# A change to a kernel

A Trainium2 kernel in Tile. Each change is traced through the code before it is run; then its result is given, and at the end why.

## The inputs

From the reference program:

~~~python
D_MODEL = 1024
BATCH = 1
SEQ = 512
DEPTH = 2
MIX_WIDTH = 2 * D_MODEL
HEAD_DIM = 64
BLOCK = 128
SWA_HEADS = (MIX_WIDTH // 4) // HEAD_DIM
SWA_KV_HEADS = SWA_HEADS // 4
SWA_WINDOW = 128
FOX_HEADS = (MIX_WIDTH // 4) // HEAD_DIM
SSM_HEAD_DIM = 64
SSM_HEADS = (MIX_WIDTH // 2) // SSM_HEAD_DIM
SSM_GROUPS = 2
SSM_STATE = 128
SSM_CONV = 4
SSM_CHUNK = 128
MEM_TOKENS = 256
MEM_HEADS = 4
MEM_HEAD_DIM = D_MODEL // MEM_HEADS
ROPE_THETA = 10000.0
EPS = 1e-6
NEG_INF = -1e30
SWA_W = SWA_HEADS * HEAD_DIM
SWA_KV_W = SWA_KV_HEADS * HEAD_DIM
FOX_W = FOX_HEADS * HEAD_DIM
SSM_W = SSM_HEADS * SSM_HEAD_DIM
SSM_BC_W = SSM_GROUPS * SSM_STATE
SSM_CONV_W = SSM_W + 2 * SSM_BC_W
IN_SPLITS = (SWA_W, SWA_KV_W, SWA_KV_W, SWA_W,
             FOX_W, FOX_W, FOX_W, FOX_HEADS, FOX_W,
             SSM_W, SSM_CONV_W, SSM_HEADS)
IN_W = SWA_W + 2 * SWA_KV_W + SWA_W + 4 * FOX_W + FOX_HEADS + SSM_W + SSM_CONV_W + SSM_HEADS
GRID_W = 64
CTX_LEN = 256
NA_HEADS = 6
def setup_inputs(seed=0):
    out = dict(first_inputs(seed))
    for name, value in second_inputs(seed + 1).items():
        if name != "x":
            out[name + "_2"] = value
    return out
def setup_inputs(seed=0):
    import zlib
    import numpy as np
    out = dict(_drawn_inputs(seed))
    spreads = {}
    factors = {'swa_sinks': 8.0,
     'ssm_norm_w': 2.934,
     'norm_xq_w': 8.0,
     'norm_mem_w': 8.0,
     'ctx_2': 2.879,
     'na_q_norm_2': 8.0,
     'na_k_norm_2': 8.0,
     'na_rpb_2': 6.704,
     'hg_norm_2': 2.961}
    for name, (base, spread) in spreads.items():
        noise = np.random.default_rng([zlib.crc32(name.encode()), seed]).standard_normal(out[name].shape)
        drawn = base * np.exp(spread * noise) if base else spread * noise
        out[name] = jnp.asarray(drawn.astype(out[name].dtype))
    for name, factor in factors.items():
        out[name] = (out[name] * factor).astype(out[name].dtype)
    return out
~~~

## The kernel

This version passes the check below. Parts that the changes do not touch are left out, as marked.

~~~python
import math
from contextlib import ExitStack, contextmanager
import numpy as np
import concourse.bass as bass
import concourse.tile as tile
from concourse import mybir
F32 = mybir.dt.float32
F32R = mybir.dt.float32r
BF = mybir.dt.bfloat16
I32 = mybir.dt.int32
U32 = mybir.dt.uint32
U8 = mybir.dt.uint8
AF = mybir.ActivationFunctionType
OP = mybir.AluOpType
AX = mybir.AxisListType
PSUM = bass.MemoryType.PSUM
P = 128
D = 1024
T = 512
KT = D // P
DEPTH = 2
NEG = -1.0e30
BIG = 1.0e37
EPS = 1e-6
O_QA, O_KA, O_VA, O_GA = 0, 512, 640, 768
O_QB, O_KB, O_VB, O_FB, O_GB = 1280, 1792, 2304, 2816, 2824
O_Z, O_XBC, O_DT = 3336, 4360, 5896
PAIR = [h for j in range(4) for h in (j, 4 + j)]
def _pieces(w, nf=1):
    k, n = w.shape
    c = nf * P
    return np.ascontiguousarray(w.reshape(k // P, P, n // c, c).transpose(2, 1, 0, 3).reshape(n // c, P, -1))
def _cols(v):
    return np.ascontiguousarray(v.reshape(-1, P).T)
def _bc(v):
    return np.ascontiguousarray(np.broadcast_to(v.reshape(1, -1), (P, v.size)))
def _heads(base, order, hd=64):
    return np.concatenate([np.arange(base + h * hd, base + (h + 1) * hd) for h in order])
def _const1():
    i = np.arange(P)
    f = np.float32
    pos = np.arange(T, dtype=f)
    inv = (1.0 / (f(10000.0) ** (np.arange(0, 64, 2, dtype=f) / f(64)))).astype(f)
    ang = (pos[:, None] * inv[None, :]).astype(f)
    cos = np.cos(ang.astype(np.float64)).astype(f).T
    sin = np.sin(ang.astype(np.float64)).astype(f).T
    c = {}
    c["up"] = (i[:, None] <= i[None, :]).astype(f)
    c["ls"] = (i[:, None] > i[None, :]).astype(f)
    prev = np.where(i[None, :] > i[:, None], 0, NEG).astype(f)
    cur = np.where(i[None, :] <= i[:, None], 0, NEG).astype(f)
    b = {"band0": np.concatenate([np.full_like(cur, NEG), cur, prev, cur], 1),
         "band": np.concatenate([prev, cur, prev, cur], 1), "caus": cur, "idb": np.eye(P, dtype=f)}
    c["causT"] = np.where(i[None, :] >= i[:, None], 0, NEG).astype(f)
    c["sgn"] = np.tile(np.concatenate([-np.ones(8), np.ones(16)]).astype(f)[None], (P, 1))
    sel = np.zeros((P, 24), f)
    for p in range(3):
        for h in range(24):
            sel[p * 24 + h, h] = 1
    b["sel"] = sel
    rope = np.concatenate([np.tile(cos, (4, 1)), np.tile(np.concatenate([-sin, sin], 0), (2, 1))], 1)
    return c, b, np.ascontiguousarray(rope)
def _pack(c):
    off, o = {}, 0
    for k, v in c.items():
        off[k] = (o, v.shape[1])
        o += v.shape[1]
    return np.ascontiguousarray(np.concatenate(list(c.values()), 1)), off
def _layout(inp):
    g = {k: np.asarray(v) for k, v in inp.items()}
    A = {}
    A["x"] = g["x"][0]
    A["mem"] = g["mem"][0]
    c, b, rope = _const1()
    A["constb"], boff = _pack(b)
    A["rope1"] = rope
    xbc = O_XBC
    ftiles = np.concatenate([
        np.arange(O_VA, O_VA + 128), np.arange(O_VB, O_VB + 512),
        np.arange(O_KA, O_KA + 128), _heads(O_QA, PAIR), _heads(O_GA, PAIR),
        np.arange(O_KB, O_KB + 512), np.arange(O_QB, O_QB + 512), np.arange(O_GB, O_GB + 512),
        np.arange(xbc + 1024, xbc + 1536), np.arange(xbc, xbc + 1024), np.arange(O_Z, O_Z + 1024),
    ])
    ncols = np.concatenate([np.arange(O_FB, O_FB + 8), np.arange(O_DT, O_DT + 16)])
    vec, vec2, c2 = {}, {}, {}
    _layout2(g, A, vec2, c2)
    c2["id"] = np.eye(P, dtype=np.float32)
    A["flip"] = np.ascontiguousarray(np.kron(np.eye(2), np.eye(64)[::-1]).astype(np.float32))
    A["const1"], coff = _pack(c)
    A["const2"], coff2 = _pack(c2)
    for l in range(DEPTH):
        w = g["w_in"][l]
        A[f"w_f{l}"] = _pieces(w[:, ftiles])
        w24 = np.concatenate([w[:, ncols], np.zeros((D, 8), w.dtype)], 1)
        A[f"w_s{l}"] = np.ascontiguousarray(w24.reshape(KT, P, 32).transpose(1, 0, 2).reshape(P, -1))
        wo = g["w_out"][l]
        wo = np.concatenate([wo[_heads(0, PAIR)], wo[512:]], 0)
        for n, (r0, r1, nf) in enumerate(((0, 512, 2), (512, 1024, 2), (1024, 2048, 1))):
            A[f"w_o{l}{n}"] = _pieces(wo[r0:r1], nf)
        for m in ("mq", "mk", "mv", "mo"):
# ... lines 101 to 111 left out
        vec[f"dsk{l}"] = np.ascontiguousarray(np.repeat(g["d_skip"][l], 64).reshape(8, P).T)
    vec["fnw"] = vec2["fnw2"] = _cols(g["final_norm_w"])
    A["vec1"], voff = _pack(vec)
    A["vec2"], voff2 = _pack(vec2)
    off = [{k: (n, *v) for k, v in d.items()} for n, d in
           (("const1", coff), ("const2", coff2), ("vec1", voff), ("vec2", voff2))]
    off = {k: v for d in off for k, v in d.items()}
    return A, off, boff
NACOL = np.arange(64)
NA_WS = np.clip(NACOL - 8, 0, 48)
NA_KS = [0, 8, 24, 32]
LV = (1, 2, 4, 8, 16)
NAORD = np.concatenate([np.arange(16), np.arange(32, 48), np.arange(16, 32), np.arange(48, 64)])
def _const2():
    f = np.float32
    i = np.arange(P)
    t = np.arange(T)
    inv = (f(10000.0) ** (-np.arange(16, dtype=f) / f(16))).astype(f)
    ar = ((t // 64).astype(f)[:, None] * inv).astype(f).astype(np.float64)
    ac = ((t % 64).astype(f)[:, None] * inv).astype(f).astype(np.float64)
    cos = np.concatenate([np.cos(ar), np.cos(ac)] * 4, 1).astype(f).T
    sin = np.concatenate([-np.sin(ar), -np.sin(ac), np.sin(ar), np.sin(ac)] * 2, 1).astype(f).T
    mask = np.zeros((P, 4, 32, 8), f)
    for j in range(4):
# ... lines 136 to 138 left out
        mask[:, j] = np.where(np.repeat(ok, 8, 0)[:, :, None], 0, NEG)
    d = {"ind2": (i[:, None] // 64 == np.arange(2)[None]).astype(f)}
    s, u = np.arange(P)[:, None] % 32, np.arange(32)[None]
    ms = []
# ... lines 143 to 148 left out
def _rpb(r):
    ci, ri = np.arange(P) // 8, np.arange(P) % 8
    u, rk = np.arange(48), np.arange(8)
    dr = rk[None, None, :] - ri[:, None, None] + 7
    dc = np.clip(u[None, :, None] - 16 - ci[:, None, None] + 15, 0, 30)
    return np.ascontiguousarray(r[:, dr, dc].transpose(1, 0, 2, 3).reshape(P, 6 * 384))
def _layout2(g, A, vec, cst):
# ... lines 156 to 163 left out
    for l in range(DEPTH):
# ... lines 165 to 176 left out
        wr = np.concatenate([g["w_router_2"][l], np.zeros((D, 16), w.dtype)], 1)
        A[f"wr{l}"] = np.ascontiguousarray(wr.reshape(KT, P, 32).transpose(1, 0, 2).reshape(P, -1))
        for nm, key in (("eg", "w_exp_gate_2"), ("eu", "w_exp_up_2")):
            A[f"{nm}{l}"] = np.ascontiguousarray(
# ... lines 181 to 186 left out
        for nm, key in (("q", "na_q_norm_2"), ("k", "na_k_norm_2")):
            vec[f"w{nm}{l}"] = np.ascontiguousarray(np.tile(g[key][l][NAORD], 2)[:, None])
        vec[f"hgn{l}"] = np.ascontiguousarray(np.tile(g["hg_norm_2"][l], 2)[:, None])
        vec[f"cw2{l}"] = np.ascontiguousarray(
            g["conv_w_2"][l].reshape(3, 2, P).transpose(2, 1, 0).reshape(P, 6))
EW = 11
FILL_NA = (0, 1) * 6
FILL_H = (1, (0, 1, 0, 1, 0, 1, 0), 1, 0)
def feat(x):
    return [x[:, k] for k in range(KT)]
class _K:
    def __init__(self, ctx, tc, A, off, boff):
        self.tc, self.nc, self.A = tc, tc.nc, A
        self.n = self.ns = 0
        self.off, self.boff = off, boff
        self.packs = {}
        self.queue, self.early, self.post = [], [], []
        self.side, self.due = iter(()), 0
        e = ctx.enter_context
        self.pools = {"one": e(tc.tile_pool(name="p_one", bufs=1)),
                      "y": e(tc.tile_pool(name="p_y", bufs=8, reuse_waits="tile"))}
        self.ps = e(tc.tile_pool(name="ps", bufs=1, space=PSUM))
        self.ps_bufs = {"g": 2, "s": 2, "t": 2, "o": 1, "a": 1}
    @contextmanager
    def scope(self, **bufs):
        self.ns += 1
        with ExitStack() as st:
            for nm, n in bufs.items():
                self.pools[nm] = st.enter_context(self.tc.tile_pool(name=f"p{self.ns}_{nm}", bufs=n, reuse_waits="tile"))
            yield
        for nm in bufs:
            del self.pools[nm]
    def nm(self, base="t"):
        self.n += 1
        return f"{base}_{self.n}"
    def tl(self, tag, shape, dt=F32):
        return self.pools[tag].tile(shape, dt, name=self.nm(tag), tag=tag)
    def one(self, name, shape, dt=F32):
        return self.pools["one"].tile(shape, dt, name=name, tag=name)
    def sm(self, name, shape, dt=F32):
        return self.pools["sm"].tile(shape, dt, name=self.nm(name), tag=name)
    def s1(self, name, shape, dt=F32):
        return self.pools["s1"].tile(shape, dt, name=self.nm(name), tag=name)
    def pt(self, tag, shape=None, dt=F32):
        return self.ps.tile(shape or [P, 512], dt, name=self.nm("ps" + tag), tag=tag, bufs=self.ps_bufs[tag])
    def pack(self, pool, *names):
        for n in names:
            t = self.pools[pool].tile([P, self.A[n].shape[1]], F32, name=n + "_sb", tag=n)
            self.nc.sync.dma_start(t, self.A[n])
            self.packs[n] = t
    def c(self, k):
        n, o, w = self.off[k]
        return self.packs[n][:, o:o + w]
    v = c
    def consts(self):
        nc = self.nc
        self.pack("one", "const2", "vec2")
        self.idf = self.c("id")
        self.onesf = self.one("onesf", [P, P])
        nc.vector.memset(self.onesf, 1.0)
    def consts1(self):
        self.pack("s1", "const1", "vec1")
        w = self.A["constb"].shape[1]
        cb = self.s1("cstb", [P, w], BF)
        self.nc.gpsimd.dma_start(cb, self.A["constb"])
        self.band0b, self.bandb, self.causb, self.idb, selb = (cb[:, o:o + n] for o, n in self.boff.values())
        self.selb = selb[:72]
    def rsqrt(self, ss, n, scale, out=None):
        a = self.s1("rq_a", [P, 36])[:, :n]
        self.nc.vector.tensor_scalar(a, ss, scale, EPS, OP.mult, OP.add)
        return self.newton(a, n, out)
    def newton(self, a, n, out=None):
        v = self.nc.vector
        yi = self.s1("rq_i", [P, 36], I32)[:, :n]
        v.tensor_scalar(yi, a.bitcast(I32), -0.5, 1597463007.0, OP.mult, OP.add)
        y = yi.bitcast(F32)
        h = self.s1("rq_h", [P, 36])[:, :n]
        v.tensor_scalar(h, a, -0.5, None, OP.mult)
        for it in range(3):
            t = self.s1("rq_t", [P, 36])[:, :n]
            v.tensor_tensor(t, y, y, OP.mult)
            v.tensor_tensor(t, t, h, OP.mult)
            y2 = out if (it == 2 and out is not None) else self.sm("rq_y", [P, 36])[:, :n]
            v.scalar_tensor_tensor(y2, t, 1.5, y, OP.add, OP.mult)
            y = y2
# ... lines 272 to 274 left out
        e = self.s1("sp_e", [P, 96])[:, :n]
        vec.scalar_tensor_tensor(e, u, -1.0, u, OP.mult, OP.max)
        act.activation(e, e, AF.Exp, scale=-1.0)
        s = self.s1("sp_s", [P, 96])[:, :n]
        vec.tensor_scalar(s, e, 2.0, None, OP.add)
        vec.reciprocal(s, s)
        vec.tensor_tensor(s, s, e, OP.mult)
        q = e
        vec.tensor_tensor(q, s, s, OP.mult)
        t = self.s1("sp_t", [P, 96])[:, :n]
        vec.tensor_scalar(t, q, 1.0 / 17, None, OP.mult)
        for d in (15, 13, 11, 9, 7, 5, 3):
            vec.scalar_tensor_tensor(t, t, 1.0 / d, q, OP.add, OP.mult)
        vec.scalar_tensor_tensor(t, t, 1.0, s, OP.add, OP.mult)
        vec.tensor_scalar(u, u, 0.0, None, OP.max)
        sp = self.s1("sp_o", [P, 96])[:, :n]
        vec.scalar_tensor_tensor(sp, t, 2.0, u, OP.mult, OP.add)
        return sp
    def to_feat(self, src, nt, dst, tag, ss=None):
        nc = self.nc
        xs = [[self.tl(tag, [P, 512]) for _ in range(2)] for _ in range(nt)]
        for s in range(2):
            for i in range(nt):
                nc.sync.dma_start(xs[i][s], src[i * P:(i + 1) * P, s * 512:(s + 1) * 512])
                if ss is not None:
                    j = self.tl("tg", [P, 512])
                    nc.scalar.activation(j, xs[i][s], AF.Square, accum_out=ss[:, s * nt + i:s * nt + i + 1])
        for k in range(KT):
            ps = self.pt("t")[:, :nt * P]
            for i in range(nt):
                nc.tensor.transpose(ps[:, i * P:(i + 1) * P], xs[i][k // 4][:, (k % 4) * P:(k % 4 + 1) * P], self.idf)
            if k % 2:
                nc.vector.tensor_copy(dst[:, k], ps)
            else:
                nc.scalar.activation(dst[:, k], ps, AF.Copy)
    def sums(self, x, nt, w=None, tag="ac"):
        acc = None
        wait = None
        def push(k=None):
            nonlocal acc, wait
            if k is None and tag == "ac":
                return acc, wait
            if wait is not None and wait is not acc:
                self.nc.vector.tensor_tensor(acc, acc, wait, OP.add)
            if k is None:
                return (acc,)
            sq = self.tl(tag if acc is None else "t", [P, 512])[:, :nt * P]
            acc = sq if acc is None else acc
            self.nc.scalar.activation(sq, x[k], AF.Square, scale=1.0 if w is None else w[:, k:k + 1])
            wait = sq
        return push
    def all_sums(self, x, nt, tag="ac"):
        push = self.sums(x, nt, None, tag)
        for k in range(KT):
            push(k)
        return push()
    def over_features(self, pq, *sums):
        cols = [[c[:, i:i + P] for c in s] for s in sums for i in range(0, s[0].shape[-1], P)]
        mm = [(n, c[j]) for j in range(2) for n, c in enumerate(cols) if j < len(c)]
        for i, (n, c) in enumerate(mm):
            self.nc.tensor.matmul(pq[:, n:n + 1], c, self.onesf[:, :1], start=i == 0, stop=i == len(mm) - 1)
        return len(cols)
    def fold(self, *sums):
        pq = self.pt("t")
        n = self.over_features(pq, *sums)
        return self.rsqrt(pq[:, :n], n, 1.0 / D)
    def row_of(self, rs, nt, tag="t"):
        pb = self.pt("t")[:, :nt * P]
        for i in range(nt):
            self.nc.tensor.transpose(pb[:, i * P:(i + 1) * P], rs[:, i:i + 1].to_broadcast([P, P]), self.idf)
        rb = self.tl(tag, [P, 512])[:, :nt * P]
        self.nc.scalar.activation(rb, pb, AF.Copy)
        return rb
    def pair(self, tag, w):
        if w <= 256:
            hl = self.tl(tag, [P, 2, 256], F32R)
            return hl[:, 0, :w], hl[:, 1, :w]
        return self.tl(tag, [P, 512], F32R)[:, :w], self.tl(tag, [P, 512], F32R)[:, :w]
    def norm(self, x, nt, wcol, bcol=None, tag="h", keep=None, rb=None, ps=None):
        out = []
        for _ in self.norm_steps(out, x, nt, wcol, bcol, tag, keep, rb, ps):
            pass
        return out
    def norm_steps(self, out, x, nt, wcol, bcol=None, tag="h", keep=None, rb=None, ps=None):
        nc = self.nc
        if rb is None:
            rb = self.row_of(self.fold(self.all_sums(feat(x), nt) if ps is None else ps), nt)
            yield
        for k in range(KT):
            t = self.tl("t", [P, 512])[:, :nt * P]
            nc.vector.scalar_tensor_tensor(t, x[:, k], wcol[:, k:k + 1], rb, OP.mult, OP.mult)
            if keep is not None:
                keep(k, t)
            hi, lo = self.pair(tag, nt * P)
            if bcol is None:
                nc.scalar.activation(hi, t, AF.Copy)
                nc.vector.tensor_tensor(lo, t, hi, OP.subtract)
# ... lines 372 to 376 left out
            yield
    def load(self, src):
        nc = self.nc
        w = src.shape[-1]
        raw = self.tl("wr", [P, 1024])[:, :w]
        nc.sync.dma_start(raw, src)
        hi = self.tl("wh", [P, 1024], F32R)[:, :w]
        nc.scalar.activation(hi, raw, AF.Copy)
        lo = self.tl("wl", [P, 1024], F32R)[:, :w]
        nc.vector.tensor_tensor(lo, raw, hi, OP.subtract)
        return hi, lo
    def ahead(self, src, *tiles):
        self.early += [self.load(src[p]) for p in tiles]
    def mm3(self, ps, a, b, first, last):
        t = self.nc.tensor
        t.matmul(ps, a[0], b[0], start=first, stop=False)
        t.matmul(ps, a[0], b[1], start=False, stop=False)
        t.matmul(ps, a[1], b[0], start=False, stop=last)
    def gemm(self, *args):
        for _ in self.steps(*args):
            pass
    def later(self, *args):
        g = self.steps(*args)
        self.queue.append(g)
        return g
    def fill(self, n=1):
        while n and self.queue:
            if next(self.queue[0], None) is None:
                self.queue.pop(0)
            else:
                n -= 1
    def aside(self):
        self.due += 1
        if self.due % 2 == 0:
            for _ in range(2):
                next(self.side, None)
    def until(self, g):
        while g in self.queue:
            self.fill()
        self.settle()
    def steps(self, src, tiles, sets, cb, nf=1, first=0):
        kk = len(sets[0])
        tiles = list(tiles)
# ... lines 420 to 425 left out
        for group in order:
# ... lines 427 to 430 left out
            for f in range(nf):
# ... lines 432 to 438 left out
                for (p, s), ps in zip(group, out):
                    cb(p * nf + f, s, ps)
            if group[-1][1] == (0 if first else len(sets) - 1):
                self.aside()
                yield True
    def gate(self, ps, out):
        t = self.tl("tg", [P, 512])[:, :ps.shape[-1]]
        self.nc.scalar.activation(t, ps, AF.Tanh, scale=0.5)
        self.nc.vector.scalar_tensor_tensor(out, t, 1.0, ps, OP.add, OP.mult)
    def hilo(self, src, tag):
        hi, lo = self.pair(tag, src.shape[-1])
        self.nc.scalar.activation(hi, src, AF.Copy)
        self.nc.vector.tensor_tensor(lo, src, hi, OP.subtract)
        return hi, lo
    def stacked(self, src, double):
        act, vec, pool = self.nc.scalar, self.nc.vector, self.nc.gpsimd
        lo_, up_ = slice(0, 64), slice(64, 128)
        if not double:
            o = [self.tl("f2", [P, 512], F32R) for _ in range(2)]
            for a, (m, n) in enumerate(((lo_, up_), (up_, lo_))):
                act.activation(o[a][m], src[m], AF.Copy)
                vec.tensor_tensor(o[a][n], src[m], o[a][m], OP.subtract)
            return o
        o = [[self.tl("f2", [P, 512], F32R) for _ in range(2)] for _ in range(2)]
        for a, (m, n) in enumerate(((lo_, up_), (up_, lo_))):
            hi, lo = o[a]
            act.activation(hi[m], src[m], AF.Copy)
            act.activation(hi[n], src[m], AF.Copy)
            vec.tensor_tensor(lo[m], src[m], hi[m], OP.subtract)
            pool.tensor_copy(lo[n], lo[m])
        return o
    def scores(self, ps, q, k, last):
        self.nc.tensor.matmul(ps, q, k[0], start=False, stop=False)
        self.nc.tensor.matmul(ps, q, k[1], start=False, stop=last)
    def settle(self):
        while self.post:
            self.post.pop(0)()
    def tokens_later(self, *args):
        self.post.append(lambda: self.tokens(*args))
    def tokens(self, src, nt, dst):
        pp = self.pt("t")[:, :nt * P]
        for i in range(nt):
            self.nc.tensor.transpose(pp[:, i * P:(i + 1) * P], src[:, i * P:(i + 1) * P], self.idf)
        self.nc.scalar.activation(dst, pp.rearrange("p (i d) -> p i d", i=nt), AF.Copy)
    def add_to(self, x, *sums):
        def cb(f, s, ps):
            self.nc.vector.tensor_tensor(x[:, f], x[:, f], ps, OP.add)
            for push in sums:
                push(f)
        return cb
    def small_weights(self, l):
        raw = self.tl("tg", [P, 512])[:, :256]
        self.nc.sync.dma_start(raw, self.A[f"w_s{l}"])
        return raw
    def mixer1(self, l, x, ps, rb):
        nc = self.nc
        A = self.A
        ten, vec, act, pool = nc.tensor, nc.vector, nc.scalar, nc.gpsimd
        wf = A[f"w_f{l}"]
        self.ahead(wf, 0, 1)
        ws = [a.rearrange("p (k c) -> p k c", k=8) for a in self.hilo(self.small_weights(l), "ws")]
        hT = self.norm(x, 4, self.v(f"nmix{l}"), rb=rb, ps=ps)
        V = []
        def cb_v(f, s, ps):
            t = self.tl("tg", [P, 512])
            act.activation(t, ps, AF.Copy)
            o = self.tl("f2", [P, 4, P])
            self.tokens_later(t, 4, o)
            V.append(o)
        rope = self.tl("f2", [P, 512])
        nc.sync.dma_start(rope, A["rope1"][:, :512])
        rops = self.tl("f2", [P, 512])
        nc.sync.dma_start(rops, A["rope1"][:, 512:])
        qk = []
        def cb_rope(f, s, ps):
            sw = self.tl("tg", [P, 512])
            for b in range(4):
                act.activation(sw[b * 32:(b + 1) * 32], ps[(b ^ 1) * 32:(b ^ 1) * 32 + 32], AF.Copy)
            o = self.tl("t", [P, 512])
            vec.tensor_tensor(o, ps, rope, OP.mult)
            pool.tensor_tensor(sw, sw, rops, OP.mult)
            vec.tensor_tensor(o, o, sw, OP.add)
            qk.append(self.stacked(o, not qk))
        def cb_gate(lst):
            def cb(f, s, ps):
                o = self.tl("f2", [P, 512])
                self.gate(ps, o)
                lst.append(o)
            return cb
        self.gemm(wf, range(2), [hT], cb_v, 1, 2)
        self.gemm(wf, (5, 2, 6, 3, 7, 4, 8, 9), [hT], lambda f, *a: (cb_v if f < 5 else cb_rope)(f, *a))
        pz = self.pt("a")[:32]
        for k in range(KT):
            self.mm3(pz, (ws[0][:, k], ws[1][:, k]), hT[k], k == 0, k == KT - 1)
        got = {}
        def logits():
            zt = self.tl("tg", [P, 512])[:32]
            act.activation(zt, pz, AF.Copy)
            yield
            pp = self.pt("t")[:, :P]
            for i in range(4):
                ten.transpose(pp[:, i * 32:(i + 1) * 32], zt[:, i * P:(i + 1) * P], self.idf[:32, :32])
            z24 = self.s1("z24", [P, 4, 24])
            vec.tensor_tensor(z24, pp.rearrange("p (i c) -> p i c", i=4)[:, :, :24], self.v(f"b24{l}")[:, None, :].to_broadcast([P, 4, 24]), OP.add)
            vec.tensor_tensor(z24, z24, self.c("sgn")[:, None, :].to_broadcast([P, 4, 24]), OP.mult)
            sp = self.softplus(z24.rearrange("p c h -> p (c h)"), 96).rearrange("p (c h) -> p c h", c=4)
            ea = self.s1("ea", [P, 16])
            act.activation(ea, self.v(f"alog{l}"), AF.Exp)
            da = self.s1("da24", [P, 4, 24])
# ... lines 548 to 556 left out
            cum = pc[:, :96].rearrange("p (c h) -> p c h", c=4)
            ten.matmul(pc[:, :96], self.c("up"), da.rearrange("p c h -> p (c h)"), start=True, stop=False)
            ten.matmul(cum[:, :, :8], self.onesf, pre, start=False, stop=True)
            ten.matmul(pc[:, 128:192], self.c("ls"), da[:, :, 8:], start=True, stop=True)
            dst = self.s1("dst", [P, 4, 16])
            act.activation(dst, pc[:, 128:192].rearrange("p (c h) -> p c h", c=4), AF.Exp)
            cm = self.s1("cm", [P, 4, 24])
            act.activation(cm, cum, AF.Copy)
            nacs = self.s1("nacs", [P, 4, 16])
            vec.tensor_scalar(nacs, cm[:, :, 8:], -1.0, None, OP.mult)
            parts = self.s1("parts", [P, 4, 72], BF)
            r = self.s1("res24", [P, 4, 24])
            vec.tensor_copy(parts[:, :, :24], cm)
# ... lines 570 to 573 left out
            yield
            pr = self.pt("t", [P, 512], BF)
            for i in range(4):
                ten.transpose(pr[:72, i * P:(i + 1) * P], parts[:, i], self.idb)
            rows = self.s1("rows", [72, 512], BF)
            vec.tensor_copy(rows, pr[:72])
            got.update(sp=sp, dst=dst, nacs=nacs, rows=rows)
        small = logits()
        next(small)
# ... lines 583 to 627 left out
        sp, dst, nacs, rows = (got[n] for n in ("sp", "dst", "nacs", "rows"))
        self.side = self.adaln(l)
        kq = []
        def cb_keep(f, s, ps):
            kq.append(self.stacked(ps, f < 18))
# ... lines 633 to 755 left out
        rb = self.row_of(self.fold(push()), 4, "f2")
        def cb_y(f, s, ps):
            t = self.tl("tg", [P, 512])
            vec.tensor_tensor(t, ps, rb, OP.mult)
            pool.tensor_tensor(x[:, f], x[:, f], t, OP.add)
            push(f)
# ... lines 762 to 766 left out
        nc, A = self.nc, self.A
        vec, act = nc.vector, nc.scalar
        mem = [[self.tl("f2", [P, 512]) for _ in range(2)] for _ in range(2)]
        ss = self.sm("ssm", [P, 4])
# ... lines 771 to 776 left out
        rs = self.rsqrt(ss[:, :2], 2, 1.0 / D)
# ... lines 778 to 794 left out
    def memory_kv(self, l, mT, between):
        A = self.A
        act = self.nc.scalar
        kT, vm = [], []
        def cbk(f, s, ps):
            kT.append(self.hilo(ps, "f2"))
        def cbv(f, s, ps):
            if f % 2 == 0:
                vm.append(self.tl("f2", [P, 2, 2, P]))
            t = self.tl("tg", [P, 512])[:, :256]
            act.activation(t, ps, AF.Copy)
            self.tokens_later(t, 2, vm[-1][:, f % 2])
        for n, cb in (("k", cbk), ("v", cbv)):
# ... lines 808 to 811 left out
    def memory1(self, l, x, mT, ps, cx):
        nc = self.nc
        A = self.A
# ... lines 815 to 818 left out
        def cbq(f, s, ps):
            qT.append(self.hilo(ps, "f2"))
# ... lines 821 to 850 left out
    def final_norm(self, ps):
        nc = self.nc
        pq = self.pt("t")[:, :8]
        self.over_features(pq, *ps)
        rr = self.one("rfin", [P, 2, 4])
        a = self.s1("rq_a", [P, 36])[:, :8]
        m = self.s1("rq_m", [P, 8])
        nc.vector.tensor_scalar(m, pq, 1.0 / D, None, OP.mult)
        nc.vector.tensor_scalar(a[:, :4], m[:, :4], EPS, None, OP.add)
        nc.vector.scalar_tensor_tensor(a[:, 4:], a[:, :4], EPS, m[:, 4:], OP.mult, OP.add)
        self.newton(a, 8, rr.rearrange("p v i -> p (v i)"))
        return rr
    def softmax_rows(self, ss, n, scale):
        vec = self.nc.vector
        w = len(ss)
# ... lines 866 to 879 left out
    def weigh(self, po, ps, blocks):
        ten = self.nc.tensor
        for b0 in range(0, len(blocks), 2):
# ... lines 883 to 890 left out
            for i, (_, v) in enumerate(bl):
                for a in range(2):
                    ten.matmul(po[a * 64:a * 64 + 64], v[:, a * 64:a * 64 + 64],
                               pT[:, (2 * i + a) * P:(2 * i + a + 1) * P],
                               start=b0 + i == 0, stop=b0 + i == len(blocks) - 1)
    def consts2(self):
        nc, A = self.nc, self.A
        self.hm = self.one("hm", [P, 5 * 32], U8)
        hm = self.tl("t", [P, 512])[:, :5 * 32]
        nc.sync.dma_start(hm, A["hmask"])
        nc.vector.tensor_copy(self.hm, hm)
        cc = self.v("cc").rearrange("p (k v) -> p k v", v=2)
        th = self.sm("cth", [P, 8, 2])
        nc.scalar.activation(th, cc, AF.Tanh, scale=0.5)
        hc = self.sm("chf", [P, 8, 2])
        nc.vector.tensor_scalar(hc, cc, 0.5, None, OP.mult)
        self.cs = self.one("cs", [P, 8, 32])
        nc.vector.memset(self.cs, 0.0)
        nc.vector.scalar_tensor_tensor(self.cs[:, :, :2], th, 1.0, hc, OP.add, OP.mult)
        lbl = self.v("lbl")
        self.lb = self.one("lb", [P, 2, 6])
        nc.vector.tensor_tensor(self.lb[:, 0], lbl[:, :6], lbl[:, 6:], OP.subtract)
        nc.vector.tensor_tensor(self.lb[:, 1], lbl[:, 6:], lbl[:, :6], OP.subtract)
        nc.scalar.activation(self.lb, self.lb, AF.Exp)
        nc.vector.tensor_scalar(self.lb, self.lb, BIG, 1.0, OP.min, OP.add)
        nc.vector.reciprocal(self.lb, self.lb)
        self.mod = [self.one(f"mod{l}", [P, 6, 8, 2]) for l in range(DEPTH)]
# ... lines 918 to 940 left out
    def mod_cols(self, l, v, n, w):
        a = self.sm("mA", [P, 8])
        b = self.sm("mB", [P, 8])
        m = self.mod[l]
        self.nc.vector.scalar_tensor_tensor(a, m[:, n + 1, :, v], 1.0, w, OP.add, OP.mult)
        self.nc.vector.tensor_copy(b, m[:, n, :, v])
        return a, b
    def add_gated(self, l, n, x, cx, *sums):
        def cb(f, s, ps):
            dst = (x if s == 0 else cx)[:, f]
            self.nc.vector.scalar_tensor_tensor(dst, ps, self.mod[l][:, n, f, s:s + 1], dst, OP.mult, OP.add)
            if sums:
                sums[s](f)
        return cb
    def mixer2(self, l, x, cx, need, rows, prev):
        nc, A = self.nc, self.A
# ... lines 957 to 977 left out
        V = []
# ... lines 979 to 1010 left out
        for nm, f0 in (("k", 3), ("q", 6)):
            sets = both if nm == "k" else mine
            raws = []
            pss = self.pt("o")
            def cb(f, s, ps, f0=f0, raws=raws, pss=pss, ns=len(sets)):
                if s == 0:
                    raws.append(self.tl("e3", [P, 768]))
                n = 4 if s == 0 else 2
                act.activation(raws[-1][:, seg[s]], ps, AF.Copy)
                sq = self.tl("tg", [P, 512])[:, :n * P]
                act.activation(sq, raws[-1][:, seg[s]], AF.Square)
                for i in range(n):
                    c = (f - f0) * 12 + s * 8 + 2 * i
                    ten.matmul(pss[:, c:c + 2], sq[:, i * P:(i + 1) * P], self.c("ind2"),
                               start=f == f0 and s == 0 and i == 0, stop=f == f0 + 2 and s == ns - 1 and i == n - 1)
# ... lines 1026 to 1054 left out
        I, got = [], []
        def cbi(f, s, ps):
            if s == 0:
                I.append(self.tl("v", [P, 9, P]))
            n = 4 if s == 0 else 2
            t = self.tl("tg", [P, 512])[:, :n * P]
            act.activation(t, ps, AF.Copy)
            self.tokens_later(t, n, I[-1][:, 4 * s:4 * s + n])
        def hgrn_in(ft):
            self.hgrn_in(ft, vf, both, mine, got)
            return self.later(vf, [21 + ft], both, cbi)
        ready = [hgrn_in(0)]
        mix = []
        for hp in range(3):
            po = self.pt("o")
            G = self.tl("n", [P, 2, 384])
# ... lines 1071 to 1119 left out
        W = 768 if need else 512
# ... lines 1121 to 1123 left out
        def cbu(f, s, ps):
            if s == 0:
                uu[f - 24] = self.tl("e3", [P, 768])
            act.activation(uu[f - 24][:, seg[s]], ps, AF.Copy)
        def cbc(f, s, ps):
            k = f - 26
            w = ps.shape[-1]
            if s == 0:
                yy[k] = self.tl("e3", [P, 768])
            z = self.tl("xc", [P, 514])
            pool.memset(z[:, 0:w + 2:w + 1], 0.0)
            vec.tensor_tensor(z[:, 1:w + 1], ps, uu[k][:, seg[s]], OP.mult)
            d = yy[k][:, seg[s]]
            vec.tensor_scalar(d, z[:, 0:w], cw[:, k, 0:1], None, OP.mult)
            for j in (1, 2):
                vec.scalar_tensor_tensor(d, z[:, j:j + w], cw[:, k, j:j + 1], d, OP.mult, OP.add)
        def cbb(f, s, ps):
            d = yy[f - 28][:, seg[s]]
            vec.tensor_tensor(d, ps, d, OP.mult)
        def out_part(n, parts, *sums):
            sets = [[self.hilo(o[:, :512], "h") for o in parts]]
            if need:
                sets.append([self.hilo(o[:, 512:], "y") for o in parts])
            self.gemm(A[f"v_o{l}{n}"], range(4), sets, self.add_gated(l, 2, x, cx, *sums), 2)
# ... lines 1148 to 1165 left out
    def hgrn_in(self, ft, vf, both, mine, out):
# ... lines 1167 to 1169 left out
        seg = [slice(0, 512), slice(512, 768)]
        def cb(f, s, ps):
            j = (f - 9) % 4
            if j == 1 and s == 0:
# ... lines 1174 to 1187 left out
    def hgrn(self, l, ft, got, I, need, om):
        nc = self.nc
        ten, vec, act, pool = nc.tensor, nc.vector, nc.scalar, nc.gpsimd
        W = 768
        SW = 768 if need else 512
        ntl = SW // P
        q, K = got[0], got[1]
        F = self.tl("z2", [P, 2, 768])
        Q = self.tl("z2", [P, 2, 768])
        vec.tensor_scalar(K, K, BIG, None, OP.min)
        act.activation(F, K, AF.Ln, bias=1.0)
# ... lines 1199 to 1218 left out
        S = self.tl("n", [P, 768])[:, :64 * ntl].rearrange("p (a i t) -> p a i t", a=2, t=32)
# ... lines 1220 to 1222 left out
        def view(t, off, *dims):
            a = t[:]
            return bass.AP(tensor=a.tensor, offset=a.offset + off, ap=[list(a.ap[0])] + [list(d) for d in dims])
        def level(n, lhs, rhs):
            ps = [self.pt("s")[:, :ntl * n].rearrange("p (i t) -> p i t", t=n) for _ in range(2)]
            for i in range(ntl):
                for a in range(2):
                    for g in range(P // n):
                        t0 = i * P + g * n
                        ten.matmul(ps[a][g * n:(g + 1) * n, i], lhs(a, g, t0), rhs(a, g, t0), start=True, stop=True)
            return ps
        def merge(m):
            k_, q_ = view(K, 0, *dims(m, W)), view(Q, 0, *dims(m, SW))
            vec.tensor_tensor(k_, k_, view(F, m, (2 * m, W // (2 * m)), (768 - m, 2), (0, m)), OP.mult)
            vec.tensor_tensor(q_, q_, view(F, 768 + m, (2 * m, SW // (2 * m)), (-768 - m, 2), (0, m)), OP.mult)
            fd = ((768, 2), (2 * m, W // (2 * m)))
            vec.tensor_tensor(view(F, 0, *fd), view(F, 0, *fd), view(F, m, *fd), OP.mult)
# ... lines 1240 to 1309 left out
        rs = self.rsqrt(ssh[:, :2 * ntl], 2 * ntl, 1.0 / 64)
# ... lines 1311 to 1325 left out
    def router(self, l, v, x, nt, tag):
# ... lines 1327 to 1329 left out
        wr = y[:, :256].rearrange("p (k e) -> p k e", k=8)
        self.nc.sync.dma_start(y[:, :256], self.A[f"wr{l}"])
        pb = self.pt("t")[:, :16]
        for k in range(KT):
            ten.matmul(pb, b2[:, k:k + 1].to_broadcast([P, P]), wr[:, k, :16], start=k == 0, stop=k == KT - 1)
        vec.tensor_copy(y[:, 256:272], pb)
        vec.tensor_tensor(wr, wr, a2[:, :, None].to_broadcast([P, 8, 32]), OP.mult)
# ... lines 1337 to 1339 left out
        def push(k=None):
            if k is not None:
                squares(k)
                wait.append(k)
            if k is None or len(wait) == 6:
                for j in wait[:4]:
                    ten.matmul(pl[32 * (j % 4):32 * (j % 4) + 32], wr[:, j], x[:, j], start=j < 4, stop=j >= 4)
                del wait[:4]
            return None if k is not None else (squares(), pl, y)
        return push
    def route(self, l, v, x, nt, cap, state, got):
        nc = self.nc
        ten, vec, act = nc.tensor, nc.vector, nc.scalar
        W = nt * P
        sums, pl, wr = state
        lb = wr[:, 256:272]
        rs = self.fold(sums)
        lt = self.tl("t", [P, 512])[:, :W]
        act.activation(lt, pl, AF.Copy)
        yield
        pp = self.pt("t")[:, :W]
        for i in range(nt):
            ten.transpose(pp[:, i * P:(i + 1) * P], lt[:, i * P:(i + 1) * P], self.idf)
        lg = self.s1(f"lg{v}", [P, 4, 16])[:, :nt]
        vec.tensor_reduce(lg, pp.rearrange("p (i g e) -> p i e g", i=nt, g=4)[:, :, :16], AX.X, OP.add)
        vec.tensor_tensor(lg, lg, rs[:, :, None].to_broadcast([P, nt, 16]), OP.mult)
        vec.tensor_tensor(lg, lg, lb[:, None, :].to_broadcast([P, nt, 16]), OP.add)
        yield
        m = self.sm(f"rm{v}", [P, 4])[:, :nt]
        vec.tensor_reduce(m, lg, AX.X, OP.max)
        wide = self.s1(f"aff{v}", [P, 4, 32])[:, :nt]
        vec.memset(wide, 0.0)
        aff = wide[:, :, :16]
        vec.tensor_tensor(aff, lg, m[:, :, None].to_broadcast([P, nt, 16]), OP.subtract)
        act.activation(aff, aff, AF.Exp)
        vec.tensor_reduce(m, aff, AX.X, OP.add)
        vec.reciprocal(m, m)
        vec.tensor_tensor(aff, aff, m[:, :, None].to_broadcast([P, nt, 16]), OP.mult)
        if v == 0:
            self.pa = self.pt("t")[:, :256]
        for i in range(nt):
            g = 32 * (2 if v else i // 2)
            ten.matmul(self.pa[g:g + 32, (i % 2) * P:(i % 2 + 1) * P], wide[:, i], self.idf, start=True, stop=True)
        yield
        for i in range(nt):
            raw, row = self.tl("in", [P, D]), self.tl("row", [P, D])
            for s in range(2):
                pq = self.pt("s")
                for k in range(4):
                    ten.transpose(pq[:, k * P:(k + 1) * P], x[:, 4 * s + k, i * P:(i + 1) * P], self.idf)
                act.activation(row[:, s * 512:(s + 1) * 512], pq, AF.Copy, scale=rs[:, i:i + 1])
                act.activation(raw[:, s * 512:(s + 1) * 512], pq, AF.Copy)
            nc.gpsimd.dma_start(self.normed[v][i * P:(i + 1) * P, :], row)
            nc.gpsimd.dma_start(self.acc[v][i * P:(i + 1) * P, :], raw)
        gate = self.s1(f"gate{v}", [P, D])
        for s in range(2):
            pq = self.pt("t")
            for k in range(4):
# ... lines 1398 to 1400 left out
        if v == 0:
# ... lines 1402 to 1407 left out
            for n in range(8):
                r = slice(0, 96 if n < 4 and self.two else 64)
                c = slice(8 * n, 8 * n + 8)
                left = (wk if n else self.pa)[r]
                vec.max(val[r, c], left)
                vec.max_index(idx[r, c], val[r, c], left)
# ... lines 1414 to 1426 left out
        for h in range(1 if v else 2):
            p0 = 64 if v else 32 * h
            f_, v_ = (a[p0:p0 + 16, :cap] for a in (fi, val))
            one = self.idf[p0:p0 + 16]
            for r in range(ne):
                o = pgs[h][r * cap:(r + 1) * cap]
                ten.matmul(o[:, :ng], f_, one[:, p0 + r:p0 + 16:ne], start=True, stop=False)
                ten.matmul(o[:, 8:16], v_, one[:, p0 + r % 2:p0 + 16:2], start=False, stop=r > 0)
                if r == 0:
                    ten.matmul(o[:, 16:32], f_, one[:, p0:p0 + 16], start=False, stop=bool(v))
                    if v == 0:
                        ten.matmul(o[:, 32:48], v_, one[:, p0:p0 + 16], start=False, stop=True)
        gi = self.s1(f"gi{v}", [P, ng], U32)
        si = self.s1(f"si{v}", [cap, 16], U32)
# ... lines 1441 to 1445 left out
        else:
# ... lines 1447 to 1451 left out
            pq = self.pt("t")
            ten.matmul(pq[:, :16], flip, both[:, 64:80], start=True, stop=True)
            ten.matmul(pq[:64, 16:48], flip[:64, :64], both[:64, 80:112], start=True, stop=True)
            for n, i0, v0, w, out in ((P, 0, 8, 8, gi), (64, 16, 32, 16, si)):
                a, b = (t[:n, i0:i0 + w] for t in (both, pq))
# ... lines 1457 to 1465 left out
    def ffn(self, l, x, cx, need, states):
        nc, A = self.nc, self.A
# ... lines 1468 to 1477 left out
        loaded = []
        def fetch():
            n = len(loaded) % (EW + len(spare))
            raw = self.tl("ew", [P, 4, 512]) if n < EW else spare[n - EW]
            nc.sync.dma_start(raw, pieces[len(loaded)].rearrange("p (k c) -> p k c", k=4))
            loaded.append(raw)
        nxt = [0]
        def eload():
            if nxt[0] == len(loaded):
                fetch()
            nxt[0] += 1
            return loaded[nxt[0] - 1]
        for _ in range(EW):
            fetch()
        streams = [(0, x, 4, 64)] + ([(1, cx, 2, 32)] if need else [])
        self.two = need
        got = {}
        run = [self.route(l, v, xs, nt, cap, states[v], got) for v, xs, nt, cap in streams]
        for _ in range(6):
            for r in run:
                next(r, None)
        self.experts(l, acts, got, eload)
        if need:
            self.reload(x, cx)
    def gather(self, v, gi, n):
        row = self.tl("in", [P, D])
        self.nc.gpsimd.indirect_dma_start(row[:], None, self.normed[v][:, :],
                                          bass.IndirectOffsetOnAxis(ap=gi[:, n:n + 1], axis=0))
        return row
    def modulated(self, v, row):
        nc = self.nc
        o = self.tl("xg", [P, KT, P])
        a2, b2 = self.mods[v]
        for s in range(2):
            pq = self.pt("t")
            for k in range(4):
                nc.tensor.transpose(pq[:, k * P:(k + 1) * P], row[:, (4 * s + k) * P:(4 * s + k + 1) * P], self.idf)
            for k in range(4):
                d = 4 * s + k
                nc.scalar.activation(o[:, d], pq[:, k * P:(k + 1) * P], AF.Identity, scale=a2[:, d:d + 1], bias=b2[:, d:d + 1])
        return o
    def experts(self, l, acts, got, eload):
        nc = self.nc
        ten, vec, act, pool = nc.tensor, nc.vector, nc.scalar, nc.gpsimd
        self.mods = {v: self.mod_cols(l, v, 3, self.v(f"n2{l}")) for v in got}
        two = 1 in got
        rows, xg, hid = {}, {}, {}
        def fetch(q):
            for v in range(1 + (two and q % 2 == 0)):
                if q < 8:
                    rows[v, q] = self.gather(v, got[v][0], q // 2 if v else q)
        def inputs(q):
            for v in range(1 + (two and q % 2 == 0)):
                if q < 8:
                    xg[v, q] = xg[v, q + v] = self.modulated(v, rows.pop((v, q)))
# ... lines 1533 to 1609 left out
    def scatter(self, v, y, si, q, n):
        for e in range(2):
            self.nc.gpsimd.indirect_dma_start(
                self.acc[v][:, :], bass.IndirectOffsetOnAxis(ap=si[:, 2 * q + e:2 * q + e + 1], axis=0),
                y[e * n:(e + 1) * n, :], None, compute_op=OP.add)
    def reload(self, x, cx):
        nc = self.nc
        ss = self.s1("ssr", [P, 6])
        for v, xs, nt, c0 in ((1, cx, 2, 0), (0, x, 4, 2)):
            for i in range(nt):
                row = self.tl("in", [P, D])
                nc.scalar.dma_start(row, self.acc[v][i * P:(i + 1) * P, :])
                j = self.tl("row", [P, D])
                nc.scalar.activation(j, row, AF.Square, accum_out=ss[:, c0 + i:c0 + i + 1])
                for s in range(2):
                    pq = self.pt("t")
                    for k in range(4):
                        nc.tensor.transpose(pq[:, k * P:(k + 1) * P], row[:, (4 * s + k) * P:(4 * s + k + 1) * P], self.idf)
                    d = xs[:, 4 * s:4 * s + 4, i * P:(i + 1) * P]
                    nc.vector.tensor_copy(d, pq.rearrange("p (k c) -> p k c", k=4))
            c = slice(c0, c0 + nt)
            self.rsqrt(ss[:, c], nt, 1.0 / D, self.rs2[:, c])
    def block2(self, x, cx, rb, dram, out):
        self.rs2 = self.one("rs2", [P, 6])
        for l in range(DEPTH):
            need = l < DEPTH - 1
            with self.scope(v=3, z2=4, n=1, e3=5, sb=1, f3=9, h=16, t=5, tg=2, xc=1, wr=2, wh=2, wl=2, sm=2, s1=1):
                states = self.mixer2(l, x, cx, need, *rb)
            self.normed = [dram.tile([n, D], F32, name=f"normed{l}{n}", tag=f"n{n}") for n in ((T, 256) if need else (T,))]
            self.acc = [dram.tile([n, D], F32, name=f"acc{l}{n}", tag=f"a{n}") for n in (T, 256)] if need else [out]
            with self.scope(ew=EW, row=4, **{"in": 4}, xg=4, hid0=2, **({"hid1": 2} if need else {}), t=5, sm=2, s1=1):
                self.ffn(l, x, cx, need, states)
            rb = None, self.rs2
def tile_body(ctx, tc, A, off, boff, out):
    nc = tc.nc
    K = _K(ctx, tc, A, off, boff)
    dram = ctx.enter_context(tc.tile_pool(name="p_dram", bufs=1, space=bass.MemoryType.DRAM))
    K.consts()
    x = K.one("x", [P, KT, T])
    cx = K.one("cx", [P, KT, 256])
    with K.scope(wr=2, wh=3, wl=3, ws=1, t=6, tg=3, h=16, f2=24, ac=2, xc=2, wm=2, sm=2, s1=1):
        ss = K.s1("ssx", [P, 8])
        K.to_feat(A["x"], 4, x, "f2", ss)
        K.consts1()
        nc.vector.tensor_tensor(ss[:, :4], ss[:, :4], ss[:, 4:], OP.add)
        rb = K.row_of(K.rsqrt(ss[:, :4], 4, 1.0 / D), 4)
        K.consts2()
        ps = None
        for l in range(DEPTH):
            mT, ps = K.mixer1(l, x, ps, rb)
            if l == 0:
                K.to_feat(A["ctx_in"], 2, cx, "f2")
            rb = None
            (ps, *pw), hcT = K.memory1(l, x, mT, ps, cx)
            for _ in K.side:
                pass
        rb = K.final_norm([ps, *pw]), hcT
    K.block2(x, cx, rb, dram, out)
def kernel(**inputs):
    import concourse.bacc as bacc
    from concourse.bass_utils import run_bass_kernel_spmd
    layout, off, boff = _layout(inputs)
    nc = bacc.Bacc("TRN2", target_bir_lowering=False, num_devices=1)
    arrays, aps = {}, {}
    for name, a in layout.items():
        a = np.ascontiguousarray(a)
        arrays[f"in_{name}_dram"] = a
        aps[name] = nc.dram_tensor(f"in_{name}_dram", a.shape, mybir.dt.from_np(a.dtype), kind="ExternalInput").ap()
    out = nc.dram_tensor("out_0_dram", (T, D), F32, kind="ExternalOutput").ap()
    with tile.TileContext(nc) as tc:
        with ExitStack() as ctx:
            tile_body(ctx, tc, aps, off, boff, out)
    r = run_bass_kernel_spmd(nc, [arrays], core_ids=[0])
    return r.results[0]["out_0_dram"].reshape(1, T, D)
~~~

## The check

Each version is built for the chip and then run in the instruction-level simulator with its race detector on. The run must end, and the outputs must be finite and agree with the reference within bounds. A version can fail by a data race, a semaphore race, a deadlock, NaN or inf, wrong values, a read of memory that it has not written, or a refusal by the build. The simulator fills memory that was never written with NaN and refuses most reads of bytes that still belong to an earlier tile. Tile gives a tile its slot at its first write; tiles of one tag take their slots in the order in which the code first writes them, while other ready work may be reordered; a deadlock over slots is found when the kernel is built.

## Change 1, to the kernel above

~~~diff
--- before.py
+++ after.py
@@ -72,7 +72,8 @@
     A["x"] = g["x"][0]
     A["mem"] = g["mem"][0]
     c, b, rope = _const1()
-    A["constb"], boff = _pack(b)
+    b, boff = _pack(b)
+    A["constb"] = b.astype(mybir.dt.np(BF))
     A["rope1"] = rope
     xbc = O_XBC
     ftiles = np.concatenate([
@@ -240,15 +241,16 @@
     v = c
     def consts(self):
         nc = self.nc
-        self.pack("one", "const2", "vec2")
+        self.pack("one", "const2")
         self.idf = self.c("id")
         self.onesf = self.one("onesf", [P, P])
         nc.vector.memset(self.onesf, 1.0)
     def consts1(self):
-        self.pack("s1", "const1", "vec1")
         w = self.A["constb"].shape[1]
         cb = self.s1("cstb", [P, w], BF)
-        self.nc.gpsimd.dma_start(cb, self.A["constb"])
+        self.nc.sync.dma_start(cb, self.A["constb"])
+        self.pack("s1", "const1")
+        self.pack("one", "vec2")
         self.band0b, self.bandb, self.causb, self.idb, selb = (cb[:, o:o + n] for o, n in self.boff.values())
         self.selb = selb[:72]
     def rsqrt(self, ss, n, scale, out=None):
@@ -290,20 +292,43 @@
         sp = self.s1("sp_o", [P, 96])[:, :n]
         vec.scalar_tensor_tensor(sp, t, 2.0, u, OP.mult, OP.add)
         return sp
-    def to_feat(self, src, nt, dst, tag, ss=None):
+    def enter(self, src, dst, w):
+        nc = self.nc
+        xs = [[self.tl("f2", [P, 512]) for _ in range(2)] for _ in range(4)]
+        for i in range(4):
+            for s, q in enumerate((nc.sync, nc.scalar)):
+                q.dma_start(xs[i][s], src[i * P:(i + 1) * P, s * 512:(s + 1) * 512])
+        self.pack("s1", "vec1")
+        ss = self.s1("ssx", [P, 8])
+        for i in range(4):
+            for s in range(2):
+                j = self.tl("tg" if s else "t", [P, 512])
+                a = ss[:, 4 * s + i:4 * s + i + 1]
+                if s:
+                    nc.scalar.activation(j, xs[i][s], AF.Square, accum_out=a)
+                else:
+                    nc.vector.tensor_tensor_reduce(j, xs[i][s], xs[i][s], 1.0, 0.0, OP.mult, OP.add, a)
+        nc.vector.tensor_tensor(ss[:, :4], ss[:, :4], ss[:, 4:], OP.add)
+        rs = self.rsqrt(ss[:, :4], 4, 1.0 / D)
+        self.turned(xs, 4, dst, range(4), True)
+        rb = self.row_of(rs, 4)
+        self.early += [self.load(w[p]) for p in range(2)]
+        self.turned(xs, 4, dst, range(4, KT), True)
+        return rb
+    def to_feat(self, src, nt, dst, tag):
         nc = self.nc
         xs = [[self.tl(tag, [P, 512]) for _ in range(2)] for _ in range(nt)]
         for s in range(2):
             for i in range(nt):
                 nc.sync.dma_start(xs[i][s], src[i * P:(i + 1) * P, s * 512:(s + 1) * 512])
-                if ss is not None:
-                    j = self.tl("tg", [P, 512])
-                    nc.scalar.activation(j, xs[i][s], AF.Square, accum_out=ss[:, s * nt + i:s * nt + i + 1])
-        for k in range(KT):
+        self.turned(xs, nt, dst)
+    def turned(self, xs, nt, dst, ks=range(KT), act=False):
+        nc = self.nc
+        for k in ks:
             ps = self.pt("t")[:, :nt * P]
             for i in range(nt):
                 nc.tensor.transpose(ps[:, i * P:(i + 1) * P], xs[i][k // 4][:, (k % 4) * P:(k % 4 + 1) * P], self.idf)
-            if k % 2:
+            if k % 2 and not act:
                 nc.vector.tensor_copy(dst[:, k], ps)
             else:
                 nc.scalar.activation(dst[:, k], ps, AF.Copy)
@@ -495,7 +520,8 @@
         A = self.A
         ten, vec, act, pool = nc.tensor, nc.vector, nc.scalar, nc.gpsimd
         wf = A[f"w_f{l}"]
-        self.ahead(wf, 0, 1)
+        if rb is None:
+            self.ahead(wf, 0, 1)
         ws = [a.rearrange("p (k c) -> p k c", k=8) for a in self.hilo(self.small_weights(l), "ws")]
         hT = self.norm(x, 4, self.v(f"nmix{l}"), rb=rb, ps=ps)
         V = []
@@ -526,6 +552,8 @@
                 lst.append(o)
             return cb
         self.gemm(wf, range(2), [hT], cb_v, 1, 2)
+        if l == 0:
+            self.consts2()
         self.gemm(wf, (5, 2, 6, 3, 7, 4, 8, 9), [hT], lambda f, *a: (cb_v if f < 5 else cb_rope)(f, *a))
         pz = self.pt("a")[:32]
         for k in range(KT):
@@ -1375,8 +1403,6 @@
         vec.tensor_reduce(m, aff, AX.X, OP.add)
         vec.reciprocal(m, m)
         vec.tensor_tensor(aff, aff, m[:, :, None].to_broadcast([P, nt, 16]), OP.mult)
-        if v == 0:
-            self.pa = self.pt("t")[:, :256]
         for i in range(nt):
             g = 32 * (2 if v else i // 2)
             ten.matmul(self.pa[g:g + 32, (i % 2) * P:(i % 2 + 1) * P], wide[:, i], self.idf, start=True, stop=True)
@@ -1493,8 +1519,9 @@
         self.two = need
         got = {}
         run = [self.route(l, v, xs, nt, cap, states[v], got) for v, xs, nt, cap in streams]
-        for _ in range(6):
-            for r in run:
+        self.pa = self.pt("a")[:, :256]
+        for i in range(6):
+            for r in run if i > 2 else run[::-1]:
                 next(r, None)
         self.experts(l, acts, got, eload)
         if need:
@@ -1648,12 +1675,8 @@
     x = K.one("x", [P, KT, T])
     cx = K.one("cx", [P, KT, 256])
     with K.scope(wr=2, wh=3, wl=3, ws=1, t=6, tg=3, h=16, f2=24, ac=2, xc=2, wm=2, sm=2, s1=1):
-        ss = K.s1("ssx", [P, 8])
-        K.to_feat(A["x"], 4, x, "f2", ss)
+        rb = K.enter(A["x"], x, A["w_f0"])
         K.consts1()
-        nc.vector.tensor_tensor(ss[:, :4], ss[:, :4], ss[:, 4:], OP.add)
-        rb = K.row_of(K.rsqrt(ss[:, :4], 4, 1.0 / D), 4)
-        K.consts2()
         ps = None
         for l in range(DEPTH):
             mT, ps = K.mixer1(l, x, ps, rb)
~~~

### Trace

1. The diff, in order.
 - `_layout`: `constb` becomes bf16 on the host; `boff` is unchanged.
 - `consts`/`consts1`: `vec2` moves to `consts1`. `cstb` is loaded by `nc.sync`. `vec1` leaves `consts1`.
 - `enter`/`to_feat`/`turned`: x is loaded on two queues. Tags f2, t, tg, `ssx`, rq_*, wr/wh/wl and PSUM "t" are touched.
 - `mixer1`: `ahead` runs only if `rb is None`; `consts2` runs after the first gemm at l = 0.
 - `route`/`ffn`: `self.pa` moves from PSUM "t" to "a", and is made before the loop. Trips 0 to 2 of the route loop run the streams in reverse order.
 - `tile_body`: `enter` replaces the old prologue.

2. `constb`. Could the sync DMA be refused? The skill's DMA page ties a cast to GpSimd; the source is now bf16 like `cb`, so nothing is cast. The first readers of the masks are in `mixer1`, after `consts1`. Closed.

3. `vec1`, `vec2` and `const1`. In `enter` the readers need `self.idf` from `const2`, packed in `consts`. `self.v("nmix0")` is read in `mixer1`, after both packs. `consts2` reads `cc` and `lbl` later still. Every name is written before its first read.

4. `enter`. f2 takes 8 of 24 slots. `ss` columns are `4*s + i`: 0..3 by `tensor_tensor_reduce` on VectorE, 4..7 by ScalarE's `accum_out`, so all 8 are written before the add of the halves. All operands of the reduce are SBUF and fp32, and both inputs are the same tile, so they start in one quadrant. `rs` is the third `rq_y` tile of `newton`; no other `rq_y` is written before `row_of` reads it. `turned` writes `dst[:, 0..3]`, then `dst[:, 4..7]`, covering all of x. Nothing here fails.

5. Early weights. Is tile 0 or 1 loaded twice, or not at all? At l = 0 `rb` is a tile, so `ahead` is skipped and `enter` has put pieces 0 and 1 in `early`. At l = 1 `rb` is None and `ahead` runs. The consuming lines of `steps` are left out, but `early` holds the same two pairs as before. wr needs 2 of 2, wh and wl 2 of 3.

6. Moved `consts2`. Does the first gemm read `hm`, `cs`, `lb` or `mod`? Its callback is `cb_v`, and `aside` steps `self.side`, still `iter(())`. `self.side = self.adaln(l)` follows later in the text. Fine.

7. `pa` in tag "a" (one buffer). Stream 1 writes rows 64:96, stream 0 rows 0:64; every matmul is a one-matmul group, so cleared bits harm nothing. Could an older "a" tile hold the bank? `router`'s choice of tag for `pl` is left out; in any case `pl` is last read by `act.activation(lt, pl, AF.Copy)` on trip 0, and `pa` is first written on trip 2, so neither waits for the other. `self.pa` exists before any route step. `vec.max` on `pa` comes after the third yield, on trip 3, when both streams have written their rows. With `need` false only 64 rows are read.

8. The reversed order of trips 0 to 2, tag by tag. Trip 0 runs to the first yield: `rs = self.fold(sums)`, then `lt`. `fold` calls `newton`, which with `out` None allocates `self.sm("rq_y", [P, 36])` three times. The ffn scope has `sm=2`, so `rq_y` has two slots. Call the tiles A, B, C; C is `rs`.
 - Stream 1 goes first: A1 in slot 0; B1 in slot 1 (it reads A1); C1 reads B1, so it takes slot 0 once A1 is released. `rs1` = slot 0.
 - Stream 0 next: A0 reads `yi`, not an `rq_y` tile, and takes slot 1 after B1's release. B0 is written by `scalar_tensor_tensor(y2, t, 1.5, y, ...)` with y = A0, so slot 1 is busy. B0 needs slot 0, hence the release of `rs1`.

9. Question: when is `rs1` released? Its readers in `route` are the multiply into `lg` on trip 1 and, after the third yield, `act.activation(row[...], pq, AF.Copy, scale=rs[:, i:i + 1])`. No yield or line between these is left out. The three yields before the row loop put that loop on trip 3, and for `i > 2` the loop uses `run` forward: stream 0, then stream 1.

10. The tag "row" on trip 3. Stream 0 has nt = 4 and writes four `row` tiles; stream 1 then writes two. Tiles of one tag are first written in code order, so stream 1's first `row` write comes after all four first writes of stream 0. Each of those is the activation with `scale=rs0`. `rs0` is C0, which reads B0. The chain:
 - B0 waits for the release of `rs1` (two slots, the other holding A0, which B0 reads);
 - `rs1` is released after stream 1's `row` activations;
 - those follow stream 0's `row` tiles in the tag;
 - those need `rs0`, which needs B0.
This is a cycle.

11. Could reordering break it? Stream 0's `rq_y` tiles cannot overtake stream 1's, being of one tag, and stream 1's `row` tiles cannot overtake stream 0's. More `row` buffers being free (4) does not change the order of first writes. Could `newton` return a copy? Lines 272-274 are left out, but they must hold its return and the head of `softplus`, and `y = y2` is what precedes them.

12. Does the same count refute the earlier version? There stream 0 is first: `rs0` holds a slot, and B1 waits for the release of `rs0`. Its readers are stream 0's `lg` and its `row` activations, first in the "row" tag, and none of them needs `rs1`. Stream 0's work on trips 1 to 3 up to that loop depends on nothing of stream 1's after B1; the fold sums, `lt` and `pp` of stream 1 do not need `rs1` either. So that order drains: the scheduler runs stream 0 ahead, releases `rs0`, then continues stream 1. The reversal on trips 0 to 2 without a reversal on trip 3 makes the two tags disagree about which stream is first.

13. Layer 0 has `need` true, so both streams exist there; layer 1 has one stream and is not affected. Weighing: steps 2 to 7 leave nothing open that fails. The cycle of steps 8 to 11 stands on every schedule, and a cycle over slots is found while the kernel is built, before any value is computed. The forecast is a deadlock over `rq_y` and `row` in layer 0's `ffn`.

Verdict before the run: it deadlocks (chance of passing: 6 in 100).

### Result

The version deadlocked.

~~~text
DeadlockException: Deadlock detected!
Tile pss_3844_18910 (needed by I-18911, InstMatmult from kernel.py::1415) is waiting for a slot of tag 's' of pool 'ps' (bufs=2); all of that tag's slots are held by pss_3840_18892, pss_3841_18899.
Tile ew_3919_19359 (needed by I-19360, InstDMACopy from kernel.py::1508) is waiting for a slot of tag 'ew' of pool 'p3_ew' (bufs=11); all of that tag's slots are held by ew_3796_18773, ew_3797_18775, ew_3798_18777, ew_3799_18779, ew_3800_18781, ew_3801_18783, ew_3802_18785, ew_3803_18787, ew_3804_18789, ew_3805_18791, ew_3806_18793.
Tile rq_y_3826_18841 (needed by I-18842, InstTensorScalarPtr from kernel.py::272) is waiting for a slot of tag 'rq_y' of pool 'p3_sm' (bufs=2); all of that tag's slots are held by rq_y_3817_18818, rq_y_3824_18836.
If the tiles on a line above must be live at the same time, raise bufs= for their tag or give some of them another tag.
  line 1702, in kernel: with tile.TileContext(nc) as tc:
~~~

## Trying a fix

Steps 8 to 11 found it: `rq_y_3817` is `rs1`, `rq_y_3824` is A0 and `rq_y_3826` is B0. The two held tag 's' tiles await stream 0's `row` activations; the `ew` line follows. Each stream's `rs` needs storage outside rotating `rq_y`, keeping the reversal.

~~~diff
--- before.py
+++ after.py
@@ -360,8 +360,8 @@
             self.nc.tensor.matmul(pq[:, n:n + 1], c, self.onesf[:, :1], start=i == 0, stop=i == len(mm) - 1)
         return len(cols)
-    def fold(self, *sums):
+    def fold(self, *sums, out=None):
         pq = self.pt("t")
         n = self.over_features(pq, *sums)
-        return self.rsqrt(pq[:, :n], n, 1.0 / D)
+        return self.rsqrt(pq[:, :n], n, 1.0 / D, out)
     def row_of(self, rs, nt, tag="t"):
         pb = self.pt("t")[:, :nt * P]
@@ -1382,5 +1382,5 @@
         sums, pl, wr = state
         lb = wr[:, 256:272]
-        rs = self.fold(sums)
+        rs = self.fold(sums, out=self.s1(f"rsf{v}", [P, 4])[:, :nt])
         lt = self.tl("t", [P, 512])[:, :W]
         act.activation(lt, pl, AF.Copy)
~~~

`newton` writes its third result into `rsf0` or `rsf1`, so `rq_y` holds only A and B, which are released inside the fold. Stream 0's fold then waits for no reader of `rs1`, and the two tags no longer form a cycle. The fold yields `nt` columns, which matches the slice. The cost is two small tiles per partition. The main risk is a further fault in the unrun parts, such as the moved prologue or `pa` in tag "a". Chance of passing: 85 in 100.

The patched version passed the check.

The patched version passed, which confirms that storage outside `rq_y` for each stream's `rs` removes the cycle. It cures the fault for the check and was not run on a chip. It adds no order and keeps the reversal of trips 0 to 2 and `pa` in tag "a"; it gives up two [P, 4] tiles in layer 0. The three changed lines, in two hunks, were run only together. The word "needs" before the patch is too strong: by the code, a third `rq_y` slot, or storage outside `rq_y` for `rs1` alone, would also break this cycle; neither was run.

## Why change 1 failed

The deciding rule is stated with the check: tiles of one tag are first written in the order in which the code writes them. A tile held across trips therefore deadlocks if its release waits for work that needs a later tile of its own tag, and that later tile can get a slot only from that release. Before the change every trip ran stream 0 first, so `rq_y`, "s" and "row" all put the same stream in front.

On a chip. The build stops while the instructions are being ordered, so no program exists and nothing reaches a chip.

The trace in hindsight. Steps 8 to 10 decided it, and they hold. Step 10 closed the cycle through "row"; the message lists tag 's', with two slots, and not "row", as waiting for a slot; its two holders wait on the `row` activations of stream 0 that step 10 names. Step 12's account of how the scheduler drains the forward order was inference; the pass of the patched version, which keeps the reversal, does not test it, and the pass of the kernel above shows only that the forward order ends. Step 7's doubt about tag "a", with the tag of `pl` left out, is settled for the check by the pass of the patched version, as are steps 2 to 6. Step 7's "neither waits for the other" is too strong: were `pl` in tag "a", `pa` would wait for the read of `pl` on trip 0, a wait that is met. Step 11 rested on left-out lines of `newton`.

To carry over. When a change reorders interleaved generators for only some trips, list each tag shared by the streams and check that a tile held across trips is released by work whose own tags put the same stream first, or that its tag has slots enough for the later tiles without that release.
